# A change to a kernel

A Trainium2 kernel in Tile. Each change is traced through the code before it is run; then its result is given, and at the end why.

## The inputs

From the reference program:

~~~python
D_MODEL = 1024
BATCH = 1
SEQ = 256
DEPTH = 2
RET_HEADS = 4
RET_DK = 64
RET_DV = 128
RET_CHUNK = 128
ROPE_BASE = 10000.0
POOL_GROUPS = 4
POOL_DIM = 128
POOL_WINDOWS = (2, 4, 8, 16)
GDN_HEADS = 4
GDN_DK = 128
GDN_DV = 128
GDN_CONV = 4
GDN_CHUNK = 64
BRANCH_W = 512
N_BRANCH = 3
MOE_GROUPS = 4
MOE_EXPERTS_PER_GROUP = 4
MOE_TOP_K = 2
MOE_HIDDEN = 512
N_EXPERTS = MOE_GROUPS * MOE_EXPERTS_PER_GROUP
DEEPNORM_ALPHA = (2 * DEPTH) ** 0.25
DEEPNORM_BETA = (8 * DEPTH) ** -0.25
LN_EPS = 1e-5
RMS_EPS = 1e-6
IN_SIZES = (RET_HEADS * RET_DK, RET_HEADS * RET_DK, RET_HEADS * RET_DV, RET_HEADS * RET_DV,
            POOL_GROUPS * POOL_DIM,
            GDN_HEADS * GDN_DK, GDN_HEADS * GDN_DK, GDN_HEADS * GDN_DV, GDN_HEADS * GDN_DV,
            GDN_HEADS, GDN_HEADS,
            N_BRANCH * D_MODEL)
IN_COLS = sum(IN_SIZES)
kernel_name = "hybrid_retention_pool_gdn_hiermoe_deepnorm"
~~~

The reference program's inputs, by name, type and shape:

~~~text
x: float32 [1, 256, 1024]
w_in: float32 [2, 1024, 7176]
pool_w: float32 [2, 4, 128, 128]
pool_scale: float32 [2, 512]
conv_w: float32 [2, 4, 1536]
A_log: float32 [2, 4]
dt_bias: float32 [2, 4]
gdn_norm_w: float32 [2, 128]
w_branch: float32 [2, 3, 512, 1024]
w_out: float32 [2, 1024, 1024]
ln1_g: float32 [2, 1024]
ln1_b: float32 [2, 1024]
router_coarse_w: float32 [2, 1024, 4]
router_coarse_b: float32 [2, 4]
router_fine_w: float32 [2, 1024, 16]
router_fine_b: float32 [2, 16]
w_gate: float32 [2, 16, 1024, 512]
w_up: float32 [2, 16, 1024, 512]
w_down: float32 [2, 16, 512, 1024]
ln2_g: float32 [2, 1024]
ln2_b: float32 [2, 1024]
~~~

## The kernel

This version passes the check below. Parts that the changes do not touch are left out, as marked.

~~~python
import math
from contextlib import ExitStack
import numpy as np
import concourse.bass as bass
import concourse.tile as tile
from concourse import mybir
from concourse._compat import with_exitstack
F32 = mybir.dt.float32
F32R = mybir.dt.float32r
I32 = mybir.dt.int32
BF16 = mybir.dt.bfloat16
AF = mybir.ActivationFunctionType
ALU = mybir.AluOpType
AX = mybir.AxisListType
ET = mybir.EngineType
PSUM = bass.MemoryType.PSUM
P = 128
T = 256
D = 1024
# ... lines 20 to 24 left out
SLOTS = 32
NE = 16
BIG = 1e30
COL = {"rqk": 0, "rv": 512, "rg": 1024, "pu": 1536, "gq": 2048, "gk": 2560, "gv": 3072, "gz": 3584,
       "ba": 4096, "gate": 4104}
GROUPS = (0, 2, 1, 3)
# ... lines 31 to 45 left out
def make_consts():
# ... lines 47 to 63 left out
    for w in WINDOWS:
        cnt = np.minimum(t + 1, w)
# ... lines 66 to 84 left out
def trunk(ctx: ExitStack, tc: tile.TileContext, x, w_in, pool_w, pool_scale, conv_w, A_log, dt_bias, gdn_norm_w,
# ... lines 86 to 89 left out
    cpool = ctx.enter_context(tc.tile_pool(name="cpool", bufs=1))
# ... lines 91 to 93 left out
    pg_ = ctx.enter_context(tc.tile_pool(name="pg", bufs=1, space=PSUM))
    uid = [0]
    def mk(shape, tag, dt=F32, bufs=1, pool_=None):
        uid[0] += 1
        return (pool_ or pool).tile(shape, dt, tag=tag, name=f"{tag}_{uid[0]}", bufs=bufs)
    def ps_a():
        return mk([P, 512], "a", bufs=4, pool_=pa)
    turn = [0]
    def ps_t():
        turn[0] += 1
        if turn[0] > 0 and turn[0] % 4 == 0:
            return mk([P, 512], "g", bufs=1, pool_=pg_)
        return mk([P, 512], "t", bufs=3, pool_=pt)
    def ps4():
        return ps_t().rearrange("p (h i) -> p h i", h=4)
    def ps2():
        return ps_t().rearrange("p (h i) -> p h i", h=2)
    def page(tag, dt=F32, bufs=1, n=1024):
        return mk([P, n], tag, dt, bufs)
    def h4(t):
        return t.rearrange("p (h i) -> p h i", h=4)
# ... lines 115 to 117 left out
        if name in dbg:
            nc.gpsimd.dma_start(dbg[name], ap)
    def small(tag, shape, dt=F32, bufs=1):
        return mk(shape, "s_" + tag, dt, bufs)
    xt = cpool.tile([P, 2, D], F32, name="xt")
    cst = cpool.tile([P, DENSE_0], F32, name="cst")
    for b in range(2):
        nc.sync.dma_start(xt[:, b, :], x[0, b * P:(b + 1) * P, :])
        if b == 0:
# ... lines 127 to 132 stand in the diff
            return cst[:, o:o + w]
        if o < DENSE_1:
            return Mb[8][:, o - DENSE_0:o - DENSE_0 + w]
        return Mb[9][:, o - DENSE_1:o - DENSE_1 + w]
    ident, lt, maskd, tri, ones = C("ident"), C("lt"), C("maskd"), C("tri"), C("ones")
    sel8, selr, sel4 = C("sel8"), C("selr"), C("sel4")
    mlev = C("mlev").rearrange("p (l i) -> p l i", l=6)
    iota = C("iota")
    band0 = C("band")[:, 0:1024].rearrange("p (g t) -> p g t", g=4)
    band1 = C("band")[:, 1024:1536].rearrange("p (g t) -> p g t", g=4)
    decay = C("decay").rearrange("p (h t) -> p h t", h=4)
    cosb = C("cos").rearrange("p (b f) -> p b f", b=2)
    sinb = C("sin").rearrange("p (b f) -> p b f", b=2)
# ... lines 146 to 158 left out
    ring = list(R)
    def unit(src, cond=None):
        r = ring.pop(0)
        ring.append(r)
        view = r.rearrange("p (a b) -> p a b", a=src.shape[1])
        if cond is None:
            nc.sync.dma_start(view, src)
        else:
            nc.sync.dma_start(view, src, cond=cond)
        return view
    def rows(ap2):
        return ap2.rearrange("(p k) c -> p k c", p=P)
    def kp(ap2):
        return ap2.rearrange("(k p) c -> p k c", p=P)
    last_pow = [None]
# ... lines 174 to 177 left out
        last_pow[0] = nc.gpsimd.tensor_tensor(r, ve, C("mhalf")[:, 0:n], op=ALU.pow)
        return r
    def layer_norm(b, halves, g_bc, b_bc):
# ... lines 181 to 196 left out
        if b == 0:
            s = slice(512, 1024)
            nc.scalar.activation(xt[:, b, s], halves[1], AF.Identity, bias=nmr, scale=r)
            nc.gpsimd.tensor_mul(xt[:, b, s], xt[:, b, s], g_bc[:, s])
            nc.gpsimd.tensor_add(xt[:, b, s], xt[:, b, s], b_bc[:, s])
    def bcast(t, src, n):
        nc.gpsimd.dma_start(t[:, 0:n], src.to_broadcast([P, n]))
        return t[:, 0:n]
    def transpose_rows(src, b, evac):
        s = src.rearrange("p (c k) -> p k c", k=8)
        for q in range(2):
            p = ps4()
            for j in range(4):
                nc.tensor.transpose(p[:, j, :], s[:, 4 * q + j, :], ident)
            evac(p, slice(4 * q, 4 * q + 4), slice(b * P, (b + 1) * P))
    def split_evac(hi, lo):
        def f(p, ks, ts_):
            nc.scalar.copy(hi[:, ks, ts_], p)
# ... lines 215 to 222 stand in the diff
        return wh, wl
    def mm3(acc, hi, lo, wh, wl, first, last):
        nc.tensor.matmul(acc, hi, wh, start=first, stop=False)
        nc.tensor.matmul(acc, lo, wh, start=False, stop=False)
        nc.tensor.matmul(acc, hi, wl, start=False, stop=last)
    def mh(t):
        return t[:, None, :].to_broadcast([P, 4, P])
    def flat(v):
# ... lines 231 to 238 stand in the diff
            acc = [ps_a(), ps_a()]
            for hf in range(2):
                u = unit(rows(w_in[l])[:, 4 * hf:4 * hf + 4, c0:c0 + 512])
                for q in range(2):
                    wh, wl = split_w(flat(u[:, 2 * q:2 * q + 2, :]))
                    for kk in range(2):
                        k = 4 * hf + 2 * q + kk
                        s = slice(kk * 512, kk * 512 + 512)
                        for b in range(2):
                            mm3(acc[b], xh[:, k, tbs[b]], xl[:, k, tbs[b]], wh[:, s], wl[:, s], k == 0, k == 7)
# ... lines 249 to 255 stand in the diff
                load_prep()
            if ci == 2:
                nc.sync.dma_start(Mb[8][:, 0:DENSE_1 - DENSE_0], consts[:, DENSE_0:DENSE_1])
                nc.sync.dma_start(Mb[9][:, 0:CONST_W - DENSE_1], consts[:, DENSE_1:CONST_W])
            for hp in range(2):
                p = ps2()
                for hh in range(2):
                    h = 2 * hp + hh
                    for b in range(2):
                        nc.tensor.transpose(p[:, hh, tbs[b]], tok[:, b, h * P:(h + 1) * P], ident)
                for hh in range(2):
                    h = 2 * hp + hh
# ... lines 268 to 279 left out
        def sm(tag, shape=None):
# ... lines 281 to 320 left out
        for s, src in ((0, K), (1, Q)):
# ... lines 322 to 330 left out
        for hh in range(2):
# ... lines 332 to 341 left out
        brk, rqs = sm("brk"), sm("rqs")
# ... lines 343 to 350 left out
        pg = ps_t()[:, 0:8]
        nc.tensor.matmul(pg, lt, g.rearrange("p b h -> p (b h)"), start=True, stop=True)
        nc.vector.tensor_copy(gp.rearrange("p b h -> p (b h)"), pg)
        for b in range(2):
            gb = ps4()
# ... lines 356 to 408 left out
        for lev in range(1, 6):
            for b in range(2):
                ul = h4(page("ul", bufs=2, n=512))
# ... lines 412 to 415 left out
                zs = h4(page("zs", bufs=2, n=512))
# ... lines 417 to 440 left out
        for b in range(2):
            po = ps4()
            vn = h4(page("ul", bufs=2, n=512))
            for c in range(2):
# ... lines 445 to 466 left out
                else:
                    last = 64 * c + 63
                    for h in range(4):
                        nc.vector.scalar_tensor_tensor(Sst[:, h, :], Sst[:, h, :], E[:, b, h, last:last + 1],
                                                       p[:, h, :], op0=ALU.mult, op1=ALU.add)
            junk = page("t2", bufs=2, n=512)
            for h in range(4):
                nc.scalar.activation(GO[:, b, h, :], po[:, h, :], AF.Identity, scale=rqs[:, b, h:h + 1])
                nc.scalar.activation(junk[:, 0:P], GO[:, b, h, :], AF.Square, accum_out=oss[:, b, h:h + 1])
        nc.vector.tensor_scalar_mul(oss, oss, 1.0 / P)
        orr = rstd_of(oss.rearrange("p b h -> p (b h)"), 8, RMS_EPS, "orr")
        orr = orr.rearrange("p (b h) -> p b h", b=2)
        dump(f"gdn_o{l}", GO)
        mixed = [None, None]
        def new_y():
            return mk([P, 4, T], "yh", F32R), mk([P, 4, T], "yl", F32R)
        def lift(r, yh, yl):
# ... lines 484 to 490 stand in the diff
                    nc.scalar.activation(gates[b][:, half * 512:half * 512 + 512], acc[b], AF.Sigmoid)
            acc = [[ps_a(), ps_a()], [ps_a(), ps_a()]]
            us = [unit(kp(w_branch[l, r])[:, 2 * hf:2 * hf + 2, :]) for hf in range(2)]
            for half in range(2):
                s = slice(half * 512, half * 512 + 512)
                ws = [split_w(u[:, :, s], 512) for u in us]
                order = [(k, b) for k in range(2) for b in range(2)] + [(k, b) for b in range(2) for k in (2, 3)]
                for k, b in order:
                    wh, wl = ws[k // 2]
                    c = slice(k % 2 * 512, k % 2 * 512 + 512)
                    mm3(acc[b][half], yh[:, k, tbs[b]], yl[:, k, tbs[b]], wh[:, c], wl[:, c], k == 0, k == 3)
                for b in range(2):
                    if first:
                        nc.vector.tensor_tensor(mixed[b][:, s], acc[b][half], gates[b][:, s], op=ALU.mult)
                    else:
                        nc.vector.tensor_tensor(gates[b][:, s], acc[b][half], gates[b][:, s], op=ALU.mult)
                        (nc.gpsimd if r == 0 else nc.vector).tensor_add(mixed[b][:, s], mixed[b][:, s], gates[b][:, s])
        def transpose_y(src, b, yh, yl):
            p = ps4()
            for h in range(4):
                nc.tensor.transpose(p[:, h, :], src[:, h, :], ident)
# ... lines 512 to 518 stand in the diff
        rv = bh4(Mb[7][:, 0:1024])
        for b in range(2):
            nc.scalar.copy(rv[:, b], h4(acc[b]))
        rot = Mb[6][:, 0:1024].rearrange("p (b c) -> p b c", b=2)
        qkT = Mb[6][:, 1024:2048].rearrange("p (j t) -> p j t", j=4)
        for b in range(2):
            src = rtok[:, b, :].rearrange("p (h s f) -> p h s f", h=8, s=2)
            dst = rot[:, b, :].rearrange("p (h s f) -> p h s f", h=8, s=2)
            xc = page("t2", bufs=2, n=512).rearrange("p (h s f) -> p h s f", h=8, s=2)
            xs = page("t2", bufs=2, n=512).rearrange("p (h s f) -> p h s f", h=8, s=2)
            nc.gpsimd.tensor_mul(xc, src, cosb[:, b, None, None, :].to_broadcast([P, 8, 2, 32]))
            nc.gpsimd.tensor_mul(xs, src, sinb[:, b, None, None, :].to_broadcast([P, 8, 2, 32]))
            nc.vector.tensor_sub(dst[:, :, 0, :], xc[:, :, 0, :], xs[:, :, 1, :])
            nc.vector.tensor_add(dst[:, :, 1, :], xs[:, :, 0, :], xc[:, :, 1, :])
            p = ps4()
# ... lines 534 to 538 left out
        for hh in range(2):
# ... lines 540 to 549 left out
        for b in range(2):
# ... lines 551 to 555 left out
            nc.scalar.copy(ro[:, b], p)
# ... lines 557 to 559 left out
        rrs = rstd_of(rmv[:, :, 1], 8, LN_EPS, "rrs")
        acc = proj(COL["rg"])
        sg = bh4(Mb[6][:, 1024:2048])
        for b in range(2):
            nc.scalar.activation(sg[:, b], h4(acc[b]), AF.Silu)
        for b in range(2):
            for h in range(4):
                nc.vector.tensor_scalar(ro[:, b, h, :], ro[:, b, h, :], rmv[:, 4 * b + h, 0:1],
                                        rrs[:, 4 * b + h:4 * b + h + 1], op0=ALU.subtract, op1=ALU.mult)
# ... lines 569 to 575 stand in the diff
        nc.gpsimd.dma_start(pw, pool_w[l].rearrange("g c d -> c g d"))
        pT = sc0
        yh, yl = new_y()
        for q in range(2):
            p = ps2()
            for gg in range(2):
                gi = 2 * q + gg
                gs = slice(gi * P, (gi + 1) * P)
                nc.tensor.matmul(p[:, gg, 0:P], pu[:, 0, gs], band0[:, gi, 0:P], start=True, stop=True)
                nc.tensor.matmul(p[:, gg, P:T], pu[:, 0, gs], band0[:, gi, P:T], start=True, stop=False)
                nc.tensor.matmul(p[:, gg, P:T], pu[:, 1, gs], band1[:, gi, :], start=False, stop=True)
            nc.vector.tensor_copy(pT[:, 2 * q:2 * q + 2, :], p)
            p = ps2()
            for gg in range(2):
                gi = 2 * q + gg
                nc.tensor.matmul(p[:, gg, :], pw[:, gi, :], pT[:, gi, :], start=True, stop=True)
            for gg in range(2):
                gi = 2 * q + gg
# ... lines 594 to 598 left out
        yh, yl = new_y()
        for b in range(2):
            transpose_y(ro[:, b], b, yh, yl)
        lift(0, yh, yl)
        acc = proj(COL["gz"])
        nwb = bcast(sm("row", [P, P]), gdn_norm_w[l:l + 1, :], P)
        nwz = Dm
        for b in range(2):
            nc.scalar.activation(nwz[:, b], h4(acc[b]), AF.Silu)
            nc.gpsimd.tensor_mul(nwz[:, b], nwz[:, b], mh(nwb))
            for h in range(4):
                nc.vector.scalar_tensor_tensor(GO[:, b, h, :], GO[:, b, h, :], orr[:, b, h:h + 1], nwz[:, b, h, :],
                                               op0=ALU.mult, op1=ALU.mult)
        yh, yl = new_y()
        for b in range(2):
            transpose_y(GO[:, b], b, yh, yl)
# ... lines 615 to 626 stand in the diff
            ws = [split_w(u[:, kk, :]) for kk in range(2)]
            order = [(kk, b) for kk in range(2) for b in range(2)] if u4 < 3 else [(kk, b) for b in range(2) for kk in range(2)]
            for kk, b in order:
                k = 2 * u4 + kk
                wh, wl = ws[kk]
                for half in range(2):
                    s = slice(half * 512, half * 512 + 512)
                    mm3(acc[b][half], mxh[:, k, tbs[b]], mxl[:, k, tbs[b]], wh[:, s], wl[:, s], k == 0, k == 7)
        for b in range(2):
            for half in range(2):
                s = slice(half * 512, half * 512 + 512)
                nc.vector.scalar_tensor_tensor(xt[:, b, s], xt[:, b, s], ALPHA, acc[b][half], op0=ALU.mult, op1=ALU.add)
            layer_norm(b, [xt[:, b, 0:512], xt[:, b, 512:1024]], lng, lnb)
        dump(f"x1_{l}", xt)
        wr = small("wsm", [P, 8, 32])
        nc.vector.memset(wr, 0.0)
        nc.gpsimd.dma_start(wr[:, :, 0:4], rows(rc_w[l]))
        nc.gpsimd.dma_start(wr[:, :, 4:20], rows(rf_w[l]))
        rbn, rb = small("rbn", [P, 20]), small("rb", [P, 20])
        nc.gpsimd.dma_start(rbn[:, 0:4], rc_b[l:l + 1, :].to_broadcast([P, 4]))
        nc.gpsimd.dma_start(rbn[:, 4:20], rf_b[l:l + 1, :].to_broadcast([P, 16]))
# ... lines 648 to 654 stand in the diff
            transpose_rows(xt[:, b, :], b, ev32)
        p = ps_t()
        for i in range(2):
            for j in range(4):
                k = 4 * i + j
                nc.tensor.matmul(p[32 * j:32 * j + 32, 0:T], wr[:, k, :], xT[:, k, :],
                                 start=i == 0, stop=i == 1, tile_position=(0, 32 * j))
        part = page("zs", bufs=2, n=512)
        nc.vector.tensor_copy(part[:, 0:T], p[:, 0:T])
        plg = ps_t()[:, 0:40].rearrange("p (b c) -> p b c", b=2)
        for b in range(2):
            routed = nc.tensor.matmul(plg[:, b, :], part[:, tbs[b]], selr, start=True, stop=True)
        lg = small("lg", [P, 2, 20])
        nc.vector.tensor_tensor(lg, plg, rb[:, None, :].to_broadcast([P, 2, 20]), op=ALU.add)
        acc = [[ps_a(), ps_a()], [ps_a(), ps_a()]]
        aid = small("row", [P, P])
        nc.gpsimd.tensor_scalar_mul(aid, ident, ALPHA)
        def start_acc(b, after):
            with tc.issue_after(after.ins):
# ... lines 674 to 685 stand in the diff
        other = lg5[:, :, None, :].to_broadcast([P, 10, 4, 4])
        own = lg5[:, :, :, None].to_broadcast([P, 10, 4, 4])
        ge, gt = (page("ul", bufs=2, n=160).rearrange("p (b x) -> p b x", b=2) for _ in range(2))
        beat = small("beat", [P, 2, 5, 4])
        nc.vector.tensor_tensor(ge.rearrange("p b (g e o) -> p (b g) e o", g=5, e=4), other, own, op=ALU.is_ge)
        nc.vector.tensor_tensor(gt.rearrange("p b (g e o) -> p (b g) e o", g=5, e=4), other, own, op=ALU.is_gt)
        nc.vector.tensor_tensor(ge, ge, C("before")[:, None, :].to_broadcast([P, 2, 80]), op=ALU.mult)
        nc.vector.tensor_tensor(ge, ge, gt, op=ALU.max)
        nc.vector.tensor_reduce(beat.rearrange("p b g e -> p (b g e)"),
                                ge.rearrange("p b (x o) -> p (b x) o", o=4), axis=AX.X, op=ALU.add)
        ohg = small("ohg", [P, 2, 4])
        nc.vector.tensor_scalar(ohg, beat[:, :, 0, :], 0.0, None, op0=ALU.is_equal)
        fine = beat[:, :, 1:5, :]
        og = ohg[:, :, :, None].to_broadcast([P, 2, 4, 4])
        sel = small("sel", [P, 2, 4, 4], BF16)
        for b in range(2):
            nc.vector.scalar_tensor_tensor(sel[:, b].rearrange("p e g -> p g e"), fine[:, b], 1.5, og[:, b],
                                           op0=ALU.is_lt, op1=ALU.mult)
        sel = sel.rearrange("p b e g -> p (b e g)")
        pp = ps_t()[:, 0:48]
        nc.tensor.matmul(pp[:, 0:32], trib, sel, start=True, stop=False)
# ... lines 707 to 734 stand in the diff
        e2, w1 = small("e2", [P, 2]), small("w1", [P, 2])
        for b in range(2):
            nc.vector.scalar_tensor_tensor(oh1[:, b], fine[:, b], 0.0, og[:, b], op0=ALU.is_equal, op1=ALU.mult)
            nc.vector.scalar_tensor_tensor(oh2[:, b], fine[:, b], 1.0, og[:, b], op0=ALU.is_equal, op1=ALU.mult)
        nc.vector.tensor_reduce(mx, lg[:, :, 0:4], axis=AX.X, op=ALU.max)
        nc.vector.tensor_sub(dif, oh2, oh1)
        nc.vector.tensor_sub(ce, lg[:, :, 0:4], b4(mx))
        nc.vector.tensor_mul(dif, dif, lg[:, :, 4:20].rearrange("p b (g e) -> p b g e", g=4))
        nc.scalar.activation(ce, ce, AF.Exp)
        nc.vector.tensor_reduce(e2, dif.rearrange("p b g e -> p b (g e)"), axis=AX.X, op=ALU.add)
        nc.vector.tensor_reduce(pg, ce, axis=AX.X, op=ALU.add)
        nc.scalar.activation(e2, e2, AF.Exp)
        nc.vector.reciprocal(pg, pg)
        nc.vector.tensor_scalar_add(w1, e2, 1.0)
        nc.vector.reciprocal(w1, w1)
        nc.vector.tensor_mul(w1, w1, pg)
        nc.vector.tensor_mul(e2, e2, w1)
        comb = small("comb", [P, 2, 4, 4])
        for b in range(2):
            nc.vector.tensor_scalar_mul(oh1[:, b], oh1[:, b], w1[:, b:b + 1])
        for b in range(2):
            nc.vector.scalar_tensor_tensor(comb[:, b].rearrange("p e g -> p g e"), oh2[:, b], e2[:, b:b + 1], oh1[:, b],
# ... lines 757 to 951 stand in the diff
    for b in range(2):
        nc.sync.dma_start(out[0, b * P:(b + 1) * P, :], xt[:, b, :])
_INS = ["x", "w_in", "pool_w", "pool_scale", "conv_w", "A_log", "dt_bias", "gdn_norm_w", "w_branch", "w_out",
        "ln1_g", "ln1_b", "router_coarse_w", "router_coarse_b", "router_fine_w", "router_fine_b",
        "w_gate", "w_up", "w_down", "ln2_g", "ln2_b"]
_OUTS = [((1, T, D), "float32")]
def kernel(**inputs):
    import concourse.bacc as _bacc
    from concourse.bass_utils import run_bass_kernel_spmd as _run
# ... lines 961 to 963 left out
    for name in _INS + ["consts"]:
        a = np.ascontiguousarray(inputs[name])
        arrays[f"in_{name}_dram"] = a
        args.append(nc.dram_tensor(f"in_{name}_dram", a.shape, mybir.dt.from_np(a.dtype), kind="ExternalInput").ap())
    for i, (shape, dtype) in enumerate(_OUTS):
        dt = mybir.dt.from_np(np.dtype(dtype))
        args.append(nc.dram_tensor(f"out_{i}_dram", shape, dt, kind="ExternalOutput").ap())
# ... lines 971 to 974 left out
~~~

## The check

Each version is built for the chip and then run in the instruction-level simulator with its race detector on. The run must end, and the outputs must be finite and agree with the reference within bounds. A version can fail by a data race, a semaphore race, a deadlock, NaN or inf, wrong values, a read of memory that it has not written, or a refusal by the build. The simulator fills memory that was never written with NaN and refuses most reads of bytes that still belong to an earlier tile. Tile gives a tile its slot at its first write; tiles of one tag take their slots in the order in which the code first writes them, while other ready work may be reordered; a deadlock over slots is found when the kernel is built.

## Change 1, to the kernel above

~~~diff
--- before.py
+++ after.py
@@ -127,6 +127,14 @@
             nc.sync.dma_start(cst[:, 0:FIRST_W], consts[:, 0:FIRST_W])
     R = [mk([P, 2048], f"R{i}") for i in range(5)]
     Mb = [mk([P, 2048], f"M{i}") for i in range(10)]
+    T16 = mk([P, 2048], "T16")
+    toks = [T16[:, 0:1024], T16[:, 1024:2048]]
+    whs, wls = [], []
+    def nxt(slots):
+        slots.append(slots.pop(0))
+        return slots[-1]
+    def slots(dt):
+        return [mk([P, 2048], n, dt) for n in ("X1", "X2", "W0", "W1")]
     def C(name):
         o, w = CONST[name]
         if o < DENSE_0:
@@ -215,8 +223,8 @@
             nc.vector.tensor_sub(lo[:, ks, ts_], p, hi[:, ks, ts_])
         return f
     def split_w(src, n=None):
-        wh = mk([P, 1024], "wh", F32R, 3)
-        wl = mk([P, 1024], "wl", F32R, 2)
+        wh = nxt(whs)
+        wl = nxt(wls)
         h, lo = (wh, wl) if n is None else (w.rearrange("p (k n) -> p k n", n=n) for w in (wh, wl))
         nc.scalar.copy(h, src)
         nc.vector.tensor_sub(lo, src, h)
@@ -231,8 +239,10 @@
         return v.rearrange("p a b -> p (a b)")
     tbs = [slice(0, P), slice(P, T)]
     for l in range(DEPTH):
-        xh = mk([P, 8, T], "xh", F32R)
-        xl = mk([P, 8, T], "xl", F32R)
+        X1, X2, W0, W1 = slots(F32R)
+        whs[:] = [W0[:, 0:1024], W0[:, 1024:2048], mk([P, 1024], "W2", F32R)]
+        wls[:] = [W1[:, 0:1024], W1[:, 1024:2048]]
+        xh, xl = (t.rearrange("p (k t) -> p k t", k=8) for t in (X1, X2))
         for b in range(2):
             transpose_rows(xt[:, b, :], b, split_evac(xh, xl))
         def proj(c0):
@@ -249,7 +259,7 @@
             return acc
         def gdn_conv(which, ci, cv):
             acc = proj(COL[which])
-            tok = page("tok", bufs=2).rearrange("p (b c) -> p b c", b=2)
+            tok = nxt(toks).rearrange("p (b c) -> p b c", b=2)
             for b in range(2):
                 nc.scalar.copy(tok[:, b, :], acc[b])
             if l == 0 and ci == 1:
@@ -484,7 +494,7 @@
             first = mixed[0] is None
             if first:
                 mixed[:] = [page(f"mix{b}") for b in range(2)]
-            gates = [page("tok", bufs=2) for b in range(2)]
+            gates = [nxt(toks) for b in range(2)]
             for half in range(2):
                 acc = proj(COL["gate"] + r * 1024 + half * 512)
                 for b in range(2):
@@ -512,7 +522,7 @@
             nc.scalar.copy(yh[:, :, tbs[b]], p)
             nc.vector.tensor_sub(yl[:, :, tbs[b]], p, yh[:, :, tbs[b]])
         acc = proj(COL["rqk"])
-        rtok = page("tok", bufs=2).rearrange("p (b c) -> p b c", b=2)
+        rtok = nxt(toks).rearrange("p (b c) -> p b c", b=2)
         for b in range(2):
             nc.scalar.copy(rtok[:, b, :], acc[b])
         acc = proj(COL["rv"])
@@ -569,7 +579,7 @@
             nc.gpsimd.tensor_mul(ro[:, b], ro[:, b], sg[:, b])
         dump(f"ret{l}", ro)
         acc = proj(COL["pu"])
-        pu = page("tok", bufs=2).rearrange("p (b c) -> p b c", b=2)
+        pu = nxt(toks).rearrange("p (b c) -> p b c", b=2)
         for b in range(2):
             nc.scalar.copy(pu[:, b, :], acc[b])
         pw = h4(page("t2", bufs=2, n=512))
@@ -615,12 +625,11 @@
         lift(2, yh, yl)
         for b in range(2):
             dump(f"mixed{l}_{b}", mixed[b])
-        mxh = mk([P, 8, T], "xh", F32R)
-        mxl = mk([P, 8, T], "xl", F32R)
+        mxh, mxl = xh, xl
         for b in range(2):
             transpose_rows(mixed[b], b, split_evac(mxh, mxl))
-        lng = bcast(page("tok", bufs=2), ln1_g[l:l + 1, :], D)
-        lnb = bcast(page("tok", bufs=2), ln1_b[l:l + 1, :], D)
+        lng = bcast(nxt(toks), ln1_g[l:l + 1, :], D)
+        lnb = bcast(nxt(toks), ln1_b[l:l + 1, :], D)
         acc = [[ps_a(), ps_a()], [ps_a(), ps_a()]]
         for u4 in range(4):
             u = unit(rows(w_out[l])[:, 2 * u4:2 * u4 + 2, :])
@@ -648,7 +657,8 @@
         for at, g in enumerate(GROUPS):
             nc.gpsimd.tensor_copy(rb[:, at:at + 1], rbn[:, g:g + 1])
             nc.gpsimd.tensor_copy(rb[:, 4 + 4 * at:8 + 4 * at], rbn[:, 4 + 4 * g:8 + 4 * g])
-        xT = mk([P, 8, T], "xh")
+        X1, X2, W0, W1 = slots(F32)
+        xT = X1.rearrange("p (k t) -> p k t", k=8)
         def ev32(p, ks, ts_):
             nc.scalar.copy(xT[:, ks, ts_], p)
         for b in range(2):
@@ -674,12 +684,6 @@
                 for half in range(2):
                     nc.tensor.matmul(acc[b][half], aid, xt[:, b, half * 512:half * 512 + 512], start=True, stop=False)
         start_acc(0, routed)
-        xth = [mk([P, D], "wh", F32R, 3) for b in range(2)]
-        xtl = [mk([P, D], "wl", F32R, 2) for b in range(2)]
-        for b in range(2):
-            nc.scalar.copy(xth[b], xt[:, b, :])
-            with tc.issue_after(last_pow[0].ins):
-                nc.gpsimd.tensor_sub(xtl[b], xt[:, b, :], xth[b])
         def b4(t):
             return t[:, :, None].to_broadcast([P, 2, 4])
         lg5 = lg.rearrange("p b (g e) -> p (b g) e", g=5)
@@ -707,28 +711,35 @@
         nc.tensor.matmul(pp[:, 16:32], onesb, sel[:, 0:16], start=False, stop=True)
         nc.tensor.matmul(pp[:, 32:48], onesb, sel[:, 0:16], start=True, stop=False)
         counted = nc.tensor.matmul(pp[:, 32:48], onesb, sel[:, 16:32], start=False, stop=True)
-        start_acc(1, counted)
         pos = small("pos", [P, 2, 16])
         nc.vector.scalar_tensor_tensor(pos.rearrange("p b e -> p (b e)"), pp[:, 0:32], 1.0, sel, op0=ALU.add, op1=ALU.mult)
-        G = mk([P, 2, NE, SLOTS], "wh", F32R, 3)
-        for b in range(2):
-            nc.vector.tensor_tensor(G[:, b], pos[:, b, :, None].to_broadcast([P, NE, SLOTS]),
-                                    iota[:, None, 0:SLOTS].to_broadcast([P, NE, SLOTS]), op=ALU.is_equal)
+        def quad_slots(q):
+            G = mk([P, 2, 4, SLOTS], "t2", F32, 2)
+            for b in range(2):
+                nc.vector.tensor_tensor(G[:, b], pos[:, b, 4 * q:4 * q + 4, None].to_broadcast([P, 4, SLOTS]),
+                                        iota[:, None, 0:SLOTS].to_broadcast([P, 4, SLOTS]), op=ALU.is_equal)
+            return [G[:, b].rearrange("p e s -> p (e s)") for b in range(2)]
+        xks = [xt[:, b, :].rearrange("p (c k) -> p k c", k=8) for b in range(2)]
+        xgs = [X1[:, 1024 * i:1024 * i + 1024].rearrange("p (k s) -> p k s", k=8) for i in range(2)]
+        def gather(dst, picks, ks, turns):
+            p = ps_t()
+            width = dst.shape[2]
+            view = p[:, 0:len(ks) * width].rearrange("p (k s) -> p k s", s=width)
+            for i, k in enumerate(ks):
+                for b in range(2):
+                    done = nc.tensor.matmul(view[:, i, :], xks[b][:, k, :], picks[b], start=b == 0, stop=b == 1)
+            if turns % 2:
+                nc.vector.tensor_copy(dst[:, ks[0]:ks[-1] + 1, :], view)
+            else:
+                nc.scalar.copy(dst[:, ks[0]:ks[-1] + 1, :], view)
+            return done
+        Gq = quad_slots(0)
         cnt = small("cnt", [P, 16], I32)
         nc.vector.tensor_copy(cnt, pp[:, 32:48])
-        turn[0] += 1
-        xg = [mk([P, 4, NE * SLOTS], "xl"), mk([P, 4, NE * SLOTS], "xh")]
-        for k in range(8):
-            p = ps_t()
-            for b in range(2):
-                for i, xx in enumerate((xth[b], xtl[b])):
-                    nc.tensor.matmul(p, xx.rearrange("p (c k) -> p k c", k=8)[:, k, :],
-                                     G[:, b].rearrange("p e s -> p (e s)"), start=b + i == 0, stop=b + i == 2)
-            if k % 2:
-                nc.scalar.copy(xg[k // 4][:, k % 4, :], p)
-            else:
-                nc.vector.tensor_copy(xg[k // 4][:, k % 4, :], p)
-        scratch = page("t2", bufs=2, n=128)
+        for i in range(4):
+            done = gather(xgs[0], Gq, [2 * i, 2 * i + 1], i)
+        start_acc(1, done)
+        scratch = page("zs", bufs=2, n=512)[:, 0:128]
         oh1, oh2, dif = (scratch[:, 32 * i:32 * i + 32].rearrange("p (b g e) -> p b g e", b=2, g=4)
                          for i in range(3))
         mx, ce, pg = small("mx", [P, 2]), small("ce", [P, 2, 4]), small("pg", [P, 2])
@@ -757,195 +768,216 @@
                                            op0=ALU.mult, op1=ALU.add)
         comb = comb.rearrange("p b e g -> p b (e g)")
         dump(f"comb{l}", comb)
-        def scatter(gT, ys, halves=(0, 1), last=False):
+        spv = nc.values_load_multi_w_load_instructions(cnt[0:1, :], engines=[ET.SP], min_val=0, max_val=T)[1]
+        dense_ring = list(ring)
+        ring[:] = [Mb[i] for i in (0, 1, 2, 3, 4, 8, 7, 9, 6, 5)] + ring + [W0, W1, X2, T16]
+        held = len(ring)
+        units = []
+        def expert_unit(i):
+            e, j = divmod(i, 6)
+            we_ = GROUPS[e % 4] * 4 + e // 4
+            if j < 4:
+                src = rows((w_up if j % 2 else w_gate)[l, we_])[:, 4 * (j // 2):4 * (j // 2) + 4, :]
+            else:
+                src = kp(w_down[l, we_])[:, 2 * (j - 4):2 * (j - 4) + 2, :]
+            units.append(unit(src, spv[e] > 0 if i >= held else None))
+        def fetch(upto):
+            while len(units) < min(upto, 6 * NE):
+                expert_unit(len(units))
+        hhs = [page("ul", bufs=2, n=512) for _ in range(2)]
+        y = page("mix0")
+        for t in hhs:
+            nc.gpsimd.memset(t, 0.0)
+        nc.gpsimd.memset(y, 0.0)
+        gu = mk([P, 512], "g", bufs=1, pool_=pg_)
+        turn[0] = -100000
+        def weigh(hi, lo, src, w):
+            nc.scalar.activation(hi, src, AF.Identity, scale=w)
+            nc.vector.scalar_tensor_tensor(lo, src, w, hi, op0=ALU.mult, op1=ALU.subtract)
+        def picks(e, base, rep, n):
+            gg = small("wsm", [P, 2, rep, n])
             for b in range(2):
-                for half in halves:
-                    for i, yy in enumerate(ys):
-                        nc.tensor.matmul(acc[b][half], gT[:, tbs[b]], yy[:, half * 512:half * 512 + 512], start=False,
-                                         stop=last and i == 1)
-        gwT = mk([P, 4, T], "tok", F32R, 2)
-        wq = small("wq", [P, 4])
-        flat_G = [G[:, b].rearrange("p e s -> p (e s)").bitcast(F32) for b in range(2)]
-        def slot_rows(after):
-            with tc.issue_after(after.ins):
-                for q in range(4):
-                    p = ps_t()
-                    for b in range(2):
-                        nc.tensor.transpose(p[:, tbs[b]], flat_G[b][:, q * P:(q + 1) * P], ident)
-                    nc.scalar.copy(gwT[:, q, :], p[:, 0:T])
-        def slot_weights(after):
-            p = ps_t()[:, 0:16].rearrange("p (q e) -> p q e", q=4)
-            with tc.issue_after(after.ins):
-                for q in range(4):
-                    for b in range(2):
-                        nc.tensor.matmul(p[:, q, :], flat_G[b][:, q * P:(q + 1) * P], comb[:, b, 4 * q:4 * q + 4],
-                                         start=b == 0, stop=b == 1)
-            w4 = scratch[:, 96:112].rearrange("p (q e) -> p q e", q=4)
-            nc.vector.tensor_tensor(w4, p, C("quad")[:, None, :].to_broadcast([P, 4, 4]), op=ALU.mult)
-            nc.vector.tensor_reduce(wq, w4, axis=AX.X, op=ALU.add)
-        def picks(e, base, tag):
-            gg = page(tag, bufs=2, n=256).rearrange("p (b s) -> p b s", b=2)
-            for b in range(2):
-                nc.vector.tensor_scalar(gg[:, b, :], iota, float(base), pos[:, b, e:e + 1], op0=ALU.add, op1=ALU.is_equal)
-            return gg
-        def widen(gg, wg, wu, ho, split):
-            if split:
-                xo = [mk([P, 8, P], "yh", F32R), mk([P, 8, P], "yl", F32R)]
-            else:
-                xo = [mk([P, 8, P], "yh")]
-            for q in range(2):
-                p = ps4()
-                for j in range(4):
-                    for b in range(2):
-                        nc.tensor.matmul(p[:, j, :], xt[:, b, :].rearrange("p (c k) -> p k c", k=8)[:, 4 * q + j, :],
-                                         gg[:, b, :], start=b == 0, stop=b == 1)
-                nc.scalar.copy(xo[0][:, 4 * q:4 * q + 4, :], p)
-                if split:
-                    nc.vector.tensor_sub(xo[1][:, 4 * q:4 * q + 4, :], p, xo[0][:, 4 * q:4 * q + 4, :])
-            pr = ps_t(), ps_t()
-            for p, w in zip(pr, (wg, wu)):
-                for hf in range(2):
-                    for q in range(2):
-                        if split:
-                            wh, wl = split_w(flat(w[hf][:, 2 * q:2 * q + 2, :]))
-                        for kk in range(2):
-                            k = 4 * hf + 2 * q + kk
-                            s = slice(kk * 512, kk * 512 + 512)
-                            if split:
-                                mm3(p, xo[0][:, k, :], xo[1][:, k, :], wh[:, s], wl[:, s], k == 0, k == 7)
-                            else:
-                                nc.tensor.matmul(p, xo[0][:, k, :], w[hf][:, 2 * q + kk, :], start=k == 0, stop=k == 7)
-            nc.scalar.activation(ho, pr[0], AF.Silu)
-            nc.vector.tensor_mul(ho, ho, pr[1])
-        def narrow(e, gg, wd, ho, split):
-            goT = mk([P, T], "s_wsm", F32R)
+                nc.vector.tensor_scalar(gg[:, b], iota[:, None, 0:n].to_broadcast([P, rep, n]), float(base),
+                                        pos[:, b, e:e + 1], op0=ALU.add, op1=ALU.is_equal)
+            return [gg[:, b, 0, :] for b in range(2)], [gg[:, b].rearrange("p r s -> p (r s)") for b in range(2)]
+        def slot_turn(e, gg, goT):
             wo = small("wo", [P, 1])
             p = ps_t()
             for b in range(2):
-                nc.tensor.transpose(p[:, tbs[b]], gg[:, b, :], ident)
+                nc.tensor.transpose(p[:, tbs[b]], gg[b], ident)
             for b in range(2):
-                nc.tensor.matmul(p[:, T:T + 1], gg[:, b, :], comb[:, b, e:e + 1], start=b == 0, stop=b == 1)
-            nc.scalar.copy(goT, p[:, 0:T])
-            nc.scalar.copy(wo, p[:, T:T + 1])
+                nc.tensor.matmul(p[:, T:T + 1], gg[b], comb[:, b, e:e + 1], start=b == 0, stop=b == 1)
+            nc.vector.tensor_copy(goT, p[:, 0:T])
+            nc.vector.tensor_copy(wo, p[:, T:T + 1])
+            return wo
+        def overflow_64(e, base):
+            u = units[6 * e:6 * e + 6]
+            gg, twice = picks(e, base, 2, 64)
+            buf = page("yh", n=768)
+            xo = buf[:, 0:512].rearrange("p (k s) -> p k s", k=8)
+            hoT = buf[:, 512:768].rearrange("p (k s) -> p k s", k=4)
+            goT = mk([P, 512], "zs", F32R, 2)[:, 0:T]
+            for i in range(2):
+                gather(xo, gg, list(range(4 * i, 4 * i + 4)), i)
+            p = ps_t()
+            for k in range(8):
+                for j in range(2):
+                    nc.tensor.matmul(p[64 * j:64 * j + 64, :], xo[:, k, :], u[j + 2 * (k // 4)][:, k % 4, :],
+                                     start=k == 0, stop=k == 7, tile_position=(0, 64 * j))
+            ho = page("yl", n=512)
+            nc.scalar.activation(ho[64:128, :], p[0:64, :], AF.Silu)
+            nc.vector.tensor_mul(ho[64:128, :], ho[64:128, :], p[64:128, :])
+            wo = slot_turn(e, twice, goT)
+            p = ps_t()
+            for k in range(4):
+                nc.tensor.transpose(p[:, 64 * k:64 * k + 64], ho[64:128, k * P:(k + 1) * P], ident[64:128, 64:128])
+            nc.scalar.copy(hoT, p[:, 0:T].rearrange("p (k s) -> p k s", k=4))
+            p = ps_t()
+            for k in range(4):
+                for j in range(2):
+                    nc.tensor.matmul(p[64 * j:64 * j + 64, :], hoT[:, k, :], u[4 + k // 2][:, k % 2, 512 * j:512 * j + 512],
+                                     start=k == 0, stop=k == 3, tile_position=(0, 64 * j))
+            yo = mk([P, 2, 512], "mix1", F32R)
+            weigh(yo[:, 0, :], yo[:, 1, :], p, wo)
+            for i in range(2):
+                for b in range(2):
+                    for j in range(2):
+                        r = slice(64 * j, 64 * j + 64)
+                        nc.tensor.matmul(acc[b][j], goT[r, tbs[b]], yo[r, i, :], start=False, stop=False)
+        def overflow_128(e, base):
+            u = units[6 * e:6 * e + 6]
+            gg, once = picks(e, base, 1, P)
+            xo = page("yh").rearrange("p (k s) -> p k s", k=8)
+            for i in range(2):
+                gather(xo, gg, list(range(4 * i, 4 * i + 4)), i)
+            pr = ps_t(), ps_t()
+            for j, p in enumerate(pr):
+                for k in range(8):
+                    nc.tensor.matmul(p, xo[:, k, :], u[j + 2 * (k // 4)][:, k % 4, :], start=k == 0, stop=k == 7)
+            ho = page("yl", n=512)
+            nc.scalar.activation(ho, pr[0], AF.Silu)
+            nc.vector.tensor_mul(ho, ho, pr[1])
+            goT = mk([P, T], "yh", F32R)
+            wo = slot_turn(e, once, goT)
             p = ps4()
             for k in range(4):
                 nc.tensor.transpose(p[:, k, :], ho[:, k * P:(k + 1) * P], ident)
-            if split:
-                hoT = [mk([P, 4, P], "zs", F32R, 2), mk([P, 4, P], "ul", F32R, 2)]
-                nc.scalar.copy(hoT[0], p)
-                nc.vector.tensor_sub(hoT[1], p, hoT[0])
-            else:
-                hoT = [h4(page("zs", bufs=2, n=512))]
-                nc.scalar.copy(hoT[0], p)
-            yo = mk([P, D], "yh", F32R), mk([P, D], "yl", F32R)
-            py = ps_t(), ps_t()
-            for k in range(4):
-                wk = wd[k // 2][:, k % 2, :]
-                if split:
-                    wh, wl = split_w(wk)
-                for half in range(2):
-                    s = slice(half * 512, half * 512 + 512)
-                    if split:
-                        mm3(py[half], hoT[0][:, k, :], hoT[1][:, k, :], wh[:, s], wl[:, s], k == 0, k == 3)
-                    else:
-                        nc.tensor.matmul(py[half], hoT[0][:, k, :], wk[:, s], start=k == 0, stop=k == 3)
+            hoT = h4(page("zs", bufs=2, n=512))
+            nc.scalar.copy(hoT, p)
+            hi, lo = mk([P, D], "mix1", F32R), mk([P, D], "yl", F32R)
             for half in range(2):
                 s = slice(half * 512, half * 512 + 512)
-                weigh(yo, py[half], wo, s)
-                scatter(goT, yo, (half,))
-        def weigh(ys, src, w, s):
-            nc.scalar.activation(ys[0][:, s], src, AF.Identity, scale=w)
-            nc.vector.scalar_tensor_tensor(ys[1][:, s], src, w, ys[0][:, s], op0=ALU.mult, op1=ALU.subtract)
-        ring[:] = [Mb[i] for i in (0, 1, 2, 3, 4, 8, 7, 9, 6, 5)] + ring
-        spv = nc.values_load_multi_w_load_instructions(cnt[0:1, :], engines=[ET.SP], min_val=0, max_val=T)[1]
-        def fetch(e):
-            we_ = GROUPS[e % 4] * 4 + e // 4
-            srcs = []
-            for i in range(2):
-                srcs += [rows(w_gate[l, we_])[:, 4 * i:4 * i + 4, :], rows(w_up[l, we_])[:, 4 * i:4 * i + 4, :]]
-            for i in range(2):
-                srcs.append(kp(w_down[l, we_])[:, 2 * i:2 * i + 2, :])
-            us = [unit(src, spv[e] > 0 if 6 * e + i >= len(ring) else None) for i, src in enumerate(srcs)]
-            return us[0:4:2], us[1:4:2], us[4:6]
-        def gate_up(e, half, w, p):
-            es = slice(e * SLOTS, (e + 1) * SLOTS)
-            for k in range(4 * half, 4 * half + 4):
+                p = ps_t()
+                for k in range(4):
+                    nc.tensor.matmul(p, hoT[:, k, :], u[4 + k // 2][:, k % 2, s], start=k == 0, stop=k == 3)
+                weigh(hi[:, s], lo[:, s], p, wo)
+                for yy in (hi, lo):
+                    for b in range(2):
+                        nc.tensor.matmul(acc[b][half], goT[:, tbs[b]], yy[:, s], start=False, stop=False)
+        def gate_up(e):
+            xg = xgs[e // 4 % 2]
+            es = slice(e % 4 * SLOTS, (e % 4 + 1) * SLOTS)
+            p, hh = gu, hhs[e % 2]
+            for k in range(8):
                 for j in range(4):
                     c = (j % 2) * 256
-                    done = nc.tensor.matmul(p[32 * j:32 * j + 32, 0:256], xg[k // 4][:, k % 4, es],
-                                     w[j // 2][half][:, k % 4, c:c + 256], start=k == 0, stop=k == 7,
+                    nc.tensor.matmul(p[32 * j:32 * j + 32, 0:256], xg[:, k, es],
+                                     units[6 * e + j // 2 + 2 * (k // 4)][:, k % 4, c:c + 256], start=k == 0, stop=k == 7,
                                      tile_position=(0, 32 * j))
-            return done
-        def scatter_quad(q, last=False):
-            ys = mk([P, D], "mix1", F32R), mk([P, D], "yl", F32R)
-            for half in range(2):
-                s = slice(half * 512, half * 512 + 512)
-                weigh(ys, y[:, s], wq[:, q:q + 1], s)
-                scatter(gwT[:, q, :], ys, (half,), last)
-        w = fetch(0)
-        gu = mk([P, 512], "g", bufs=1, pool_=pg_).rearrange("p (i c) -> p i c", i=2)
-        turn[0] = -1000
-        p = gu[:, 0]
-        gate_up(0, 0, w, p)
-        for e in range(NE):
-            done = gate_up(e, 1, w, p)
-            if e % 4 == 0:
-                if e:
-                    scatter_quad(e // 4 - 1)
-                y = page("mix0")
-            hh = page("ul", bufs=2, n=512)
             nc.scalar.activation(hh[64:128, 0:256], p[0:64, 0:256], AF.Silu)
             nc.vector.tensor_mul(hh[64:128, 256:512], hh[64:128, 0:256], p[64:128, 0:256])
-            if e == 0:
-                slot_rows(done)
-                slot_weights(done)
-            with tc.issue_after(done.ins):
-                n = nc.values_load(cnt[0:1, e:e + 1], engines=[ET.PE, ET.DVE, ET.Activation], min_val=0, max_val=T,
-                                   skip_runtime_bounds_check_because="a count of tokens, at most T")
-            gg = picks(e, SLOTS, "t2")
-            ho, ho_more = page("mix1", n=512), page("ul", bufs=2, n=512)
-            with tc.If(n > SLOTS):
-                with tc.If(n > SLOTS + P):
-                    widen(picks(e, SLOTS + P, "zs"), w[0], w[1], ho_more, False)
-                widen(gg, w[0], w[1], ho, True)
-            if e + 1 < NE:
-                w_next = fetch(e + 1)
-                p_next = gu[:, (e + 1) % 2]
-                gate_up(e + 1, 0, w_next, p_next)
+        def turned(e):
+            hh = hhs[e % 2]
             p = ps_t()[:, 0:128].rearrange("p (c s) -> p c s", c=2)
             for c in range(2):
                 nc.tensor.transpose(p[:, c, :], hh[64:128, 256 + c * P:256 + (c + 1) * P], ident[64:128, 64:128])
             hT = small("hT", [P, 2, 2, SLOTS])
             nc.vector.tensor_copy(hT, p.rearrange("p c (f s) -> p f c s", f=2))
+            return hT
+        def down(e, hT):
             p = ps_t()
             for k in range(4):
                 for j in range(4):
                     nc.tensor.matmul(p[32 * j:32 * j + 32, 0:256], hT[:, k // 2, k % 2, :],
-                                     w[2][k // 2][:, k % 2, 256 * j:256 * j + 256], start=k == 0, stop=k == 3,
+                                     units[6 * e + 4 + k // 2][:, k % 2, 256 * j:256 * j + 256], start=k == 0, stop=k == 3,
                                      tile_position=(0, 32 * j))
             ys = slice(32 * (e % 4), 32 * (e % 4) + 32)
-            if e % 4 < 3:
-                y4 = page("zs", bufs=2, n=256)
-                nc.scalar.copy(y4, p[:, 0:256])
             for j in range(4):
-                dst, rs = y[ys, 256 * j:256 * j + 256], slice(32 * j, 32 * j + 32)
-                if e % 4 < 3:
-                    nc.gpsimd.tensor_copy(dst, y4[rs, :])
-                elif j % 2:
-                    nc.vector.tensor_copy(dst, p[rs, 0:256])
+                dst, src = y[ys, 256 * j:256 * j + 256], p[32 * j:32 * j + 32, 0:256]
+                if j % 2:
+                    nc.vector.tensor_copy(dst, src)
                 else:
-                    nc.scalar.copy(dst, p[rs, 0:256])
-            with tc.If(n > SLOTS):
-                with tc.If(n > SLOTS + P):
-                    narrow(e, picks(e, SLOTS + P, "zs"), w[2], ho_more, False)
-                narrow(e, gg, w[2], ho, True)
-            if e + 1 < NE:
-                w, p = w_next, p_next
-        scatter_quad(NE // 4 - 1, True)
+                    nc.scalar.copy(dst, src)
+        def slot_rows(G, q):
+            p = ps_t()
+            for b in range(2):
+                nc.tensor.transpose(p[:, tbs[b]], G[b], ident)
+            for b in range(2):
+                nc.tensor.matmul(p[:, T:T + 4], G[b], comb[:, b, 4 * q:4 * q + 4], start=b == 0, stop=b == 1)
+            gT = mk([P, 512], "zs", F32R, 2)[:, 0:T]
+            nc.scalar.copy(gT, p[:, 0:T])
+            wq, w4 = small(("mx", "pg")[q % 2], [P, 1]), small("ce", [P, 4])
+            nc.vector.tensor_tensor(w4, p[:, T:T + 4], C("quad"), op=ALU.mult)
+            nc.vector.tensor_reduce(wq, w4, axis=AX.X, op=ALU.add)
+            return gT, wq
+        def scatter(gT, wq, last=False):
+            hi, lo = mk([P, D], "mix1", F32R), mk([P, D], "yl", F32R)
+            for half in range(2):
+                s = slice(half * 512, half * 512 + 512)
+                weigh(hi[:, s], lo[:, s], y[:, s], wq)
+                for i, yy in enumerate((hi, lo)):
+                    for b in range(2):
+                        nc.tensor.matmul(acc[b][half], gT[:, tbs[b]], yy[:, s], start=False, stop=last and i == 1)
+        fetch(held)
+        ahead = small("brk", [P, 1])
+        nc.scalar.activation(ahead, comb[:, 0, 0:1], AF.Silu)
+        ns = {}
+        rowsq = {}
+        Gs = {0: Gq}
+        for e in range(NE):
+            q = e // 4
+            ns[e] = nc.values_load(cnt[0:1, e:e + 1], engines=[ET.PE, ET.DVE, ET.Activation], min_val=0, max_val=T,
+                                   skip_runtime_bounds_check_because="a count of tokens, at most T")
+            with tc.If(ns[e] > 0):
+                with tc.If(ns[e] > SLOTS) as more:
+                    with tc.If(ns[e] > SLOTS + 64) as most:
+                        overflow_128(e, SLOTS)
+                        gate_up(e)
+                    with most.Else():
+                        overflow_64(e, SLOTS)
+                        gate_up(e)
+                    with tc.If(ns[e] > SLOTS + P):
+                        overflow_64(e, SLOTS + P)
+                        with tc.If(ns[e] > SLOTS + P + 64):
+                            overflow_64(e, SLOTS + P + 64)
+                with more.Else():
+                    gate_up(e)
+            if e:
+                hT = turned(e - 1)
+            if e % 4 == 1 and q < 3:
+                Gs[q + 1] = quad_slots(q + 1)
+            if q < 3:
+                ks = ([], [0, 1], [2, 3, 4], [5, 6, 7])[e % 4]
+                if ks:
+                    gather(xgs[(q + 1) % 2], Gs[q + 1], ks, e)
+            if e % 4 == 2:
+                rowsq[q] = slot_rows(Gs[q], q)
+            if e % 4 == 1 and q:
+                scatter(*rowsq[q - 1])
+            if e:
+                with tc.If(ns[e - 1] > 0):
+                    down(e - 1, hT)
+            fetch(6 * e + 4 + held)
+        hT = turned(NE - 1)
+        with tc.If(ns[NE - 1] > 0):
+            down(NE - 1, hT)
+        scatter(*rowsq[3], True)
         turn[0] = 0
+        gb = ring[0]
         ring[:] = [r for r in ring if any(r is x_ for x_ in R)]
-        lng = bcast(page("tok", bufs=2), ln2_g[l:l + 1, :], D)
-        lnb = bcast(page("yh"), ln2_b[l:l + 1, :], D)
+        lng, lnb = gb[:, 0:1024], gb[:, 1024:2048]
+        nc.sync.dma_start(lng, ln2_g[l:l + 1, :].to_broadcast([P, D]))
+        nc.sync.dma_start(lnb, ln2_b[l:l + 1, :].to_broadcast([P, D]))
         for b in range(2):
             layer_norm(b, acc[b], lng, lnb)
         dump(f"x2_{l}", xt)
~~~

### Trace

1. The hunks, in order.
- `T16` with two halves `toks`; `nxt` rotates lists; `slots` makes tags X1, X2, W0, W1 (8 KiB each, bufs 1).
- `split_w` takes `whs` (W0 halves, W2) and `wls` (W1 halves).
- `xh`, `xl` become X1, X2 in F32R, once per layer.
- `tok`, `gates`, `rtok`, `pu`, ln1 `lng`/`lnb` come from `toks`; `mxh, mxl = xh, xl`.
- `slots(F32)` before the router; `xT` is X1.
- `xth`/`xtl` removed; `G` per quad in "t2"; fp32 `gather` into `xgs` (X1 halves); `start_acc(1)` moved; `turn[0] += 1` dropped; `scratch` in "zs".
- Expert loop rewritten: ring of 19, `hhs` ("ul"), `y` ("mix0"), `gu` (PSUM "g"), overflow paths, nested If/Else.
- ln2 rows loaded into `ring[0]` from the sync queue.

2. SBUF. Removed: tok 8, xh 8, xl 8, wh 12, wl 8, together 44 KiB. Added: T16 8, four slots 32, W2 4, also 44 KiB. The largest tiles of "yh", "yl", "mix1" stay 4 KiB, and `gg` is 256 floats like `wr`. No growth.

3. Can rotation overwrite something still needed? `gates` takes both halves of T16. `rtok` is read by the rotary products before `pu` exists, and `pu` by the band matmuls before the next printed `lift`. `ws = [split_w(...)...]` keeps two pairs alive, and `wls` has two entries. `mxh` is written after `lift(2, ...)`, whose `proj` is the last printed reader of `xh`. Lines 268 to 279 and 594 to 598 are left out. All these are accesses to live tiles, so Tile tracks write-after-read.

4. `slots(F32)`. The F32R tiles are last read by the `w_out` matmuls. X1 is first written by `ev32`, all 8×256 columns. W0, W1, X2 are ring entries 15 to 17 and T16 entry 18; `fetch(held)` fills them whole with `cond=None`, because `i >= held` is false. They are F32, so the sync DMA does not cast. No byte of an earlier tile is read.

5. Ring arithmetic. `held` = 10+5+4 = 19, so unit i overwrites unit i−19. `fetch(6*e+4+held)` reaches unit 6e+22 and overwrites up to 6e+3.
- e=0: units 19 to 22 replace 0 to 3, after `gate_up(0)`. Units 4, 5 survive for `down(0)` at e=1, and go in the fetch that follows it (23 to 28).
- e=7: up to 64, replacing up to 45; `down(7)` needs 46, 47, intact.
- e=13: capped at 96; unit 95 replaces 76, which `down(12)` has just read.
A unit skipped by `spv[e] > 0` is read only under `ns[e] > 0` or `ns[e - 1] > 0`, loaded from the same `cnt`.

6. ln2 rows. 96 mod 19 = 1, so `ring[0]` is Mb[1], last holding unit 77 (expert 12, read in `down(12)`). Both halves are written before `layer_norm`. The source repeats; the Trainium skill, "DMA: Bandwidth & Descriptors", allows a repeating source and ties only cast and accumulate to GpSimd. The filter restores the five R tiles.

7. `xgs`. The router matmuls read `xT` before `gather` writes the same tile. Quad 0: k pairs, 256 columns of PSUM each. Quad q+1 is gathered at e%4 = 1, 2, 3 with k = [0,1], [2,3,4], [5,6,7], at most 384 columns, into the half that quad q−1 has finished with. Each `view[:, i, :]` group closes (b=0, b=1) before the next `start`, so clearing the bank's bits harms no open sum. The dropped `turn[0] += 1` only shifts which gather lands in "g"; it is evacuated before `gu` is written.

8. Slot cycles.
- "t2" (2): G0 until `slot_rows` at e=2, G1 from e=1 to 6, G2 from 5 to 10, G3 from 9 to 14. Never three.
- "zs" (2): `scratch` ends with `comb`; `gT` lives from 4q+2 to 4q+5, the last to the final scatter; each overflow needs one more (`goT` or `hoT`).
- "ul" (2): `ge`, `gt` end at `beat`; then only `hhs`.
- `overflow_128`: `goT` follows `xo` in "yh" after the `pr` matmuls; `lo` follows `ho` in "yl" after the transposes. `pr` takes two of three "t" banks.
- `wq` alternates "mx", "pg", both free after `e2`.
Every wait is on a reader earlier in program order.

9. Skipped experts. With count 0, `turned` still reads `hh[64:128, 256:512]` and `scatter` reads all of `y`. `nc.gpsimd.memset(t, 0.0)` and `nc.gpsimd.memset(y, 0.0)` cover the first reads; later contents are stale but finite. An empty expert has zero columns in G, so its `wq` and `gT` rows are 0. Is `y` overwritten early? `down(4q−1)` runs at e=4q; at e=4q+1 `scatter(*rowsq[q - 1])` stands before `down(4q)`. The order holds. `gate_up(e)` writes `hhs[e % 2]`, and `turned(e - 1)` reads the other.

10. Overflow coverage. Counts 33 to 96: 64 slots from base 32. Above 96: 128 from 32. Above 160: base 160; above 224: base 224, reaching 288 > 256. The values of `iota` are left out; `quad_slots` and `picks` use it alike.

11. `overflow_64`. `u[j + 2*(k//4)]` gives gate for j=0 and up for j=1, matching `expert_unit`. The two open groups lie in partitions 0:64 and 64:128; the Trainium skill, "PSUM — Partial Sum Buffer", makes groups in different quadrants independent. Only `ho[64:128]` is written and read; the product has one PSUM input. `twice` duplicates the slots, so `goT` and `wo` rows 64 to 127 serve output half 1. The same page warns of different row tiles writing one bank: row tile 0 writes `acc[b][0]`, row tile 64 writes `acc[b][1]`, separate tiles. Both operands are F32R, written by ScalarE or VectorE.

12. If bodies. `ns[e]` is loaded on PE, DVE and Activation; every instruction inside uses those three, the GpSimd copies being gone. `most.Else()` and `more.Else()` directly follow their If. ScalarE and VectorE share a bank in `down` and `slot_rows`; Tile serialises such a pair within a tile. `gu` is first written in a nested branch and read only after its own matmuls in that branch, whose k=0 `start` overwrites all four quadrants. How the builder places that slot is not printed.

13. Weighing. No fault followed from the printed lines: ring distance, slot counts and first writes all close. The riskiest new accesses are the unconditional reads of `hh` and `y` after a skipped branch, closed by the memsets, and the reuse of unit 6e+4, closed by `fetch(6 * e + 4 + held)` standing after `down(e - 1)`. The remaining risk is the builder's handling of four-deep If/Else with `gu`. A pass is forecast.

Verdict before the run: it passes the check (chance of passing: 66 in 100).

### Result

The version deadlocked.

~~~text
DeadlockException: Deadlock detected!
Tile s_row_1444_12340 (needed by I-12341, InstTensorScalarPtr from kernel.py::681) is waiting for a slot of tag 's_row' of pool 'pool' (bufs=1); all of that tag's slots are held by s_row_1395_11869.
Tile t2_846_7219 (needed by I-7220, InstTensorTensor from kernel.py::719) is waiting for a slot of tag 't2' of pool 'pool' (bufs=2); all of that tag's slots are held by t2_388_3397, t2_616_5301.
Tile zs_462_3987 (needed by I-3925, BassTileConditionalBlock from kernel.py::941) is waiting for a slot of tag 'zs' of pool 'pool' (bufs=2); only 1 of that tag's slots is held (by zs_447_3886), but this control-flow block can't start until as many are free as its body uses.
If the tiles on a line above must be live at the same time, raise bufs= for their tag or give some of them another tag.
  line 1003, in kernel: with tile.TileContext(nc) as tc:
~~~

## Trying a fix

The third line names the blocker. Tile numbers, recounted through the expert loop, make `zs_447` the `gT` that `slot_rows` writes at e=2 in layer 0, and `zs_462` the `hoT` of `overflow_128` inside the block of e=3. That block starts only when as many "zs" slots are free as its body uses; one free slot is not enough. `gT` is released only by `scatter(*rowsq[q - 1])` at e=5, behind the blocks of e=3 to 5. Step 8 counted one overflow tile at a time. The "t2" line is downstream: `t2_846` is G3 at e=9, `t2_388` and `t2_616` are G1 and G2. The "s_row" line is layer 1's `aid`, likely downstream too. The change set it off by giving `gT` the tag "zs". A repair must keep `gT` out of every tag that the bodies use. "W2" suits: its last readers are the `w_out` matmuls, and `gT` lives never overlap.

~~~diff
--- before.py
+++ after.py
@@ -915,5 +915,5 @@
             for b in range(2):
                 nc.tensor.matmul(p[:, T:T + 4], G[b], comb[:, b, 4 * q:4 * q + 4], start=b == 0, stop=b == 1)
-            gT = mk([P, 512], "zs", F32R, 2)[:, 0:T]
+            gT = mk([P, T], "W2", F32R)
             nc.scalar.copy(gT, p[:, 0:T])
             wq, w4 = small(("mx", "pg")[q % 2], [P, 1]), small("ce", [P, 4])
~~~

With `gT` in "W2", no "zs" tile lives across an overflow block, so both slots are free at each start. One slot of "W2" suffices: each `gT` runs from e=4q+2 to the scatter at 4q+5, and the next is written at 4q+6. It takes 1 KiB of an existing 4 KiB slot, so space does not grow. The bodies use no tile of tag "t2", where G lies, and they allocate none in the tag of `hhs`. What remains is a fault in later blocks or the run that the deadlock hid. Chance of passing: 73 in 100.

The patched version passed the check.

The run confirms that "zs" held across the blocks was the fault and that nothing behind it fails the check; the patched version was not run on a chip. The patch cures the fault for the check and keeps the whole change. With one "W2" slot, each `gT` waits for the scatter of the one before, which stands earlier in the code. The try's sentence that a repair must keep `gT` out of every tag that the bodies use is too strict: the message also offers a larger `bufs=`, so that enough slots stay free beside `gT`, if SBUF has room for it. That was not run. The printed code shows no other place to mend.

## Why change 1 failed

The deciding rule comes from the message's line on "zs": a control-flow block starts only when as many slots of a tag are free as its body uses. The scatter that frees `gT` needs `y` from `down(3)`, which needs `gate_up(3)` inside the waiting block, so the waits form a cycle. Before the change `gwT` lay under "tok", and no "zs" tile crossed an If.

On a chip. The build stops while the instructions are being ordered, so no program exists and nothing reaches a chip.

The trace in hindsight. Step 8 went wrong. It had the right lifetime, "`gT` lives from 4q+2 to 4q+5", but took "each overflow needs one more (`goT` or `hoT`)" as the need, as if tiles inside an If took slots one after another in straight-line code. The need is set per block, not per overflow call.

The body of `tc.If(ns[e] > 0)` has four "zs" allocations: `hoT` in `overflow_128` and `goT` in three calls of `overflow_64`. Three such blocks stand between the write of `gT` and its `scatter`. The reader that frees the slot is later in program order than the first waiting block, which makes "Every wait is on a reader earlier in program order" false.

Step 12 visited the If bodies for engines, Else placement, shared banks and `gu`, but not for "zs" slots. Step 13 repeated the error in saying that slot counts close, and placed the remaining risk on the nested If/Else with `gu`. The space sum of step 2 and the ring numbers of steps 5 and 6 recount correctly.

To carry over. When a change keeps a tile alive across a `tc.If`, list every allocation of the same tag in the whole body, all nested and Else branches included, and set them against the slots still free at entry. The plain count is not the need: the body here makes four "zs" tiles and passes with two slots once neither is held across the block. If the tile's last reader depends on the block, do not count on one free slot for a body that allocates the tag several times; give the long-lived tile a tag that the body does not use, or raise `bufs=` so that enough slots stay free beside it.
